# A change to a kernel

A Trainium2 kernel in Tile. Each change is traced through the code before it is run; then its result is given, and at the end why.

## The inputs

From the reference program:

~~~python
D_MODEL = 1024
BATCH = 1
SEQ = 1024
DEPTH = 1
CONV_WIDTH = D_MODEL // 2
RWKV_WIDTH = D_MODEL - CONV_WIDTH
RWKV_HEAD = 64
RWKV_HEADS = RWKV_WIDTH // RWKV_HEAD
CONV_K = 31
DECAY_LORA = 64
A_LORA = 64
GATE_LORA = 160
D_FF = 2816
FFN_CONV_K = 3
N_RWKV_IN = 3 * RWKV_WIDTH + DECAY_LORA + A_LORA + GATE_LORA
N_IN = 2 * CONV_WIDTH + N_RWKV_IN
RWKV_SPLITS = (RWKV_WIDTH, 2 * RWKV_WIDTH, 3 * RWKV_WIDTH,
               3 * RWKV_WIDTH + DECAY_LORA, 3 * RWKV_WIDTH + DECAY_LORA + A_LORA)
RMS_EPS = 1e-6
LN_EPS = 1e-5
LNX_EPS = 64e-5
kernel_name = 'hymba_conformer_rwkv7_convffn_adaln'
_drawn_inputs = setup_inputs
def setup_inputs(seed: int = 0) -> dict:
    key = jax.random.key(seed)
    ks = jax.random.split(key, 32)
    L = DEPTH
    nrm = lambda k, shape, s: jax.random.normal(k, shape, jnp.float32) * s
    return {
        'x': nrm(ks[0], (BATCH, SEQ, D_MODEL), 1.0),
        'c': nrm(ks[1], (BATCH, D_MODEL), 1.0),
        'ada_w': nrm(ks[2], (L, D_MODEL, 6 * D_MODEL), 0.5 * D_MODEL ** -0.5),
        'ada_b': nrm(ks[3], (L, 6 * D_MODEL), 0.02),
        'mix_pre_g': 1.0 + nrm(ks[4], (L, D_MODEL), 0.05),
        'mix_post_g': 1.0 + nrm(ks[5], (L, D_MODEL), 0.05),
        'w_in': nrm(ks[6], (L, D_MODEL, N_IN), D_MODEL ** -0.5),
        'conv_dw_w': nrm(ks[7], (L, CONV_K, CONV_WIDTH), CONV_K ** -0.5),
        'conv_dw_b': nrm(ks[8], (L, CONV_WIDTH), 0.02),
        'conv_ln_g': 1.0 + nrm(ks[9], (L, CONV_WIDTH), 0.05),
        'conv_ln_b': nrm(ks[10], (L, CONV_WIDTH), 0.02),
        'rwkv_mu': jax.random.uniform(ks[11], (L, N_RWKV_IN), jnp.float32),
        'w0': jax.random.uniform(ks[12], (L, RWKV_WIDTH), jnp.float32, minval=-5.0, maxval=1.0),
        'w2': nrm(ks[13], (L, DECAY_LORA, RWKV_WIDTH), 0.5 * DECAY_LORA ** -0.5),
        'a0': nrm(ks[14], (L, RWKV_WIDTH), 0.5),
        'a2': nrm(ks[15], (L, A_LORA, RWKV_WIDTH), 0.5 * A_LORA ** -0.5),
        'g2': nrm(ks[16], (L, GATE_LORA, RWKV_WIDTH), GATE_LORA ** -0.5),
        'k_k': 0.85 + nrm(ks[17], (L, RWKV_WIDTH), 0.05),
        'k_a': 1.0 + nrm(ks[18], (L, RWKV_WIDTH), 0.05),
        'r_k': nrm(ks[19], (L, RWKV_HEADS, RWKV_HEAD), 0.1),
        'lnx_g': 1.0 + nrm(ks[20], (L, RWKV_WIDTH), 0.05),
        'lnx_b': nrm(ks[21], (L, RWKV_WIDTH), 0.02),
        'w_out': nrm(ks[22], (L, D_MODEL, D_MODEL), D_MODEL ** -0.5),
        'ffn_pre_g': 1.0 + nrm(ks[23], (L, D_MODEL), 0.05),
        'ffn_post_g': 1.0 + nrm(ks[24], (L, D_MODEL), 0.05),
        'w_up': nrm(ks[25], (L, D_MODEL, 2 * D_FF), D_MODEL ** -0.5),
        'ffn_dw_w': nrm(ks[26], (L, FFN_CONV_K, 2 * D_FF), FFN_CONV_K ** -0.5),
        'ffn_dw_b': nrm(ks[27], (L, 2 * D_FF), 0.02),
        'w_down': nrm(ks[28], (L, D_FF, D_MODEL), D_FF ** -0.5),
    }
def setup_inputs(seed=0):
    import zlib
    import numpy as np
    out = dict(_drawn_inputs(seed))
    spreads = {}
    factors = {'mix_pre_g': 2.736,
     'mix_post_g': 3.394,
     'conv_dw_b': 7.297,
     'conv_ln_g': 15.844,
     'conv_ln_b': 38.348,
     'w2': 4.748,
     'k_k': 34.796,
     'k_a': 4.057,
     'lnx_g': 19.837,
     'lnx_b': 52.64,
     'ffn_pre_g': 2.963,
     'ffn_post_g': 4.189,
     'ffn_dw_b': 7.504}
    for name, (base, spread) in spreads.items():
        noise = np.random.default_rng([zlib.crc32(name.encode()), seed]).standard_normal(out[name].shape)
        drawn = base * np.exp(spread * noise) if base else spread * noise
        out[name] = __import__('jax').numpy.asarray(drawn.astype(out[name].dtype))
    for name, factor in factors.items():
        out[name] = (out[name] * factor).astype(out[name].dtype)
    return out
~~~

## The kernel

This version passes the check below. Lines that stand in the diff are not repeated here, as marked.

~~~python
import math
import numpy as np
import concourse.bass as bass
import concourse.tile as tile
from concourse import mybir
F32 = mybir.dt.float32
F32R = mybir.dt.float32r
AF = mybir.ActivationFunctionType
ALU = mybir.AluOpType
PSUM = bass.MemoryType.PSUM
DRAM = bass.MemoryType.DRAM
P = 128
D = 1024
T = 1024
HT = 512
NK = D // P
NC = HT // 64
CW = 512
NFF = 2816
NU = NFF // P
NM = 2 * NU
KC = 31
DEC = math.exp(-0.5)
_cols = {}
_n = 0
for _name, _k in (("c", 8), ("ada_b", 48), ("mix_pre_g", 8), ("mix_post_g", 8),
                  ("ffn_pre_g", 8), ("ffn_post_g", 8), ("conv_w", 4 * KC), ("conv_b", 4),
                  ("ln_g", 4), ("ln_b", 4), ("mu", 15), ("w0", 4), ("a0", 4), ("k_k", 4),
                  ("k_a", 4), ("r_k", 4), ("lnx_g", 4), ("lnx_b", 4), ("ffn_w", 3 * NM),
                  ("ffn_b", NM)):
    _cols[_name] = _n
    _n += _k
NPV = _n
_cc = {}
_m = 0
for _name, _k in (("ident", 128), ("bones", 128), ("cblk", 128), ("nmean", 128), ("m_mq", 64),
                  ("m_a", 64), ("m_off", 64), ("ones", 1), ("hind", 2), ("reset", 512)):
    _cc[_name] = _m
    _m += _k
NCC = _m
def constants():
    t = np.zeros((P, NCC), np.float32)
    i = np.arange(P)
    t[:, _cc["ident"]:_cc["ident"] + 128] = np.eye(P)
    blk = (i[:, None] // 64 == i[None, :] // 64).astype(np.float32)
    t[:, _cc["bones"]:_cc["bones"] + 128] = blk
    t[:, _cc["cblk"]:_cc["cblk"] + 128] = np.eye(P) - blk / 64
    t[:, _cc["nmean"]:_cc["nmean"] + 128] = -1.0 / CW
    s, u = i[:, None] % 64, np.arange(64)[None, :]
    t[:, _cc["m_mq"]:_cc["m_mq"] + 64] = u >= s
    t[:, _cc["m_a"]:_cc["m_a"] + 64] = u > s
    t[:, _cc["m_off"]:_cc["m_off"] + 64] = u // 16 > s // 16
    t[:, _cc["ones"]] = 1
    t[:64, _cc["hind"]] = 1
    t[64:, _cc["hind"] + 1] = 1
    t[:, _cc["reset"]:_cc["reset"] + 512] = (np.arange(512) % 64 != 0)
    return t
def build(nc, tc, I, O):
    V, S, G, TE = nc.vector, nc.scalar, nc.gpsimd, nc.tensor
    cp = tc.alloc_tile_pool(name="const", bufs=1)
    pv = cp.tile([P, NPV], F32, name="pv")
    nc.sync.dma_start(pv, I["pv"])
    cst = cp.tile([P, NCC], F32, name="cst")
    nc.scalar.dma_start(cst, I["cst"])
    w2a2 = cp.tile([P, 512], F32, name="w2a2")
    nc.scalar.dma_start(w2a2, I["w2a2"])
    g2t = cp.tile([P, 512], F32, name="g2t")
    nc.scalar.dma_start(g2t, I["g2a"])
    g2b = cp.tile([32, 512], F32, name="g2b")
    nc.scalar.dma_start(g2b, I["g2b"])
    def col(name, j=0, n=1):
        o = _cols[name] + j
        return pv[:, o:o + n]
    def cc(name, n):
        return cst[:, _cc[name]:_cc[name] + n]
    ident, bones, cblk, nmean = (cc(n, 128) for n in ("ident", "bones", "cblk", "nmean"))
    m_mq, m_a, m_off = (cc(n, 64) for n in ("m_mq", "m_a", "m_off"))
    ones, hind, reset = cc("ones", 1), cc("hind", 2), cc("reset", 512)
    eps = cp.tile([P, 4], F32, name="eps")
    for j, e in enumerate((1e-6, 1e-5, 64e-5, 0.0)):
        V.memset(eps[:, j:j + 1], e)
    EPS_RMS, EPS_LN, EPS_LNX, ZERO = (eps[:, j:j + 1] for j in range(4))
    om = cp.tile([P, 15], F32, name="om")
    V.tensor_scalar(om, col("mu", 0, 15), -1.0, 1.0, ALU.mult, ALU.add)
    oka = cp.tile([P, 4], F32, name="oka")
    V.tensor_scalar(oka, col("k_a", 0, 4), -1.0, 1.0, ALU.mult, ALU.add)
    sc = cp.tile([P, 8], F32, name="sc")
    S.activation(sc, col("c", 0, 8), AF.Silu, bias=ZERO)
    mod = cp.tile([P, 48], F32, name="mod")
    carry_q = cp.tile([P, 15], F32, name="carry_q")
    carry_u = cp.tile([P, 4, 30], F32, name="carry_u")
# ... lines 92 to 104 stand in the diff
        hi = wp.tile([P, n], F32R, name=f"wh_{name}", tag="wh")
        S.copy(hi, w)
        lo = wp.tile([P, n], F32R, name=f"wl_{name}", tag="wl")
        G.tensor_tensor(lo, w, hi.bitcast(F32), ALU.subtract)
        return hi, lo
    def split(hi, lo, src, hi_eng=None, lo_eng=None):
        if hi_eng is V:
            V.tensor_copy(hi, src)
        else:
            S.copy(hi, src)
        (lo_eng or V).tensor_tensor(lo, src, hi.bitcast(F32), ALU.subtract)
    def mm3(ps, w, x, first, last):
        (wh, wl), (xh, xl) = w, x
        TE.matmul(ps, wh, xh, start=first, stop=False)
# ... lines 119 to 156 stand in the diff
        for part in (1, 0):
            j = part * 8 + k
            w = wp.tile([P, 1024], F32, name=f"ada{j}", tag="w", bufs=2)
            nc.sync.dma_start(w, I["ada1"][2 * k + 1 - part])
            ps = bank(f"ada{j}")
            for kk in range(NK):
                TE.matmul(ps[:, 0:1], w[:, kk * P:(kk + 1) * P], sc[:, kk:kk + 1], start=kk == 0, stop=kk == NK - 1)
            V.tensor_tensor(mod[:, j:j + 1], ps[:, 0:1], col("ada_b", j), ALU.add)
            if part == 1:
                V.scalar_tensor_tensor(gm[:, k:k + 1], mod[:, j:j + 1], 1.0, col("mix_pre_g", k), ALU.add, ALU.mult)
    def modulate(x, rb, g, b, name):
        V.tensor_tensor(x, x, rb, ALU.mult)
        hh = hp.tile([P, HT], F32R, name=f"hh{name}", tag="hh")
        hl = hp.tile([P, HT], F32R, name=f"hl{name}", tag="hl")
        S.activation(hh, x, AF.Identity, scale=g, bias=b)
        G.tensor_scalar(x, x, g, b, ALU.mult, ALU.add)
        V.tensor_tensor(hl, x, hh.bitcast(F32), ALU.subtract)
        return hh, hl
# ... lines 175 to 183 stand in the diff
                else:
                    V.scalar_tensor_tensor(acc, w, sc[:, k:k + 1], acc, ALU.mult, ALU.add)
# ... lines 186 to 210 stand in the diff
            G.tensor_copy(q[:n, 0:1], carry_q[:n, j:j + 1])
        S.activation(q[:n, 1:], ps[:n], AF.Identity, scale=col("mu", j)[:n], bias=ZERO[:n])
        V.scalar_tensor_tensor(out, ps[:n], om[:n, j:j + 1], q[:n, 0:HT], ALU.mult, ALU.add)
        if half == 0:
            G.tensor_copy(carry_q[:n, j:j + 1], q[:n, HT:HT + 1])
# ... lines 216 to 224 stand in the diff
            G.tensor_copy(u[:, 0:30], carry_u[:, ct])
        V.tensor_tensor(u[:, 30:], pu, sg, ALU.mult)
        if half == 0:
# ... lines 228 to 239 stand in the diff
            V.tensor_scalar(acc, u[:, 0:HT], cw(0), col("conv_b", ct), ALU.mult, ALU.add)
            for k in range(1, KC):
# ... lines 242 to 261 stand in the diff
            nc.sync.dma_start(mixed[half][ct], accs[ct])
    def lora(h, half):
        la = rw.tile([P, HT], F32, name=f"la{half}", tag="la", bufs=1)
        shifted(in_tile(h, 8, f"la{half}"), half, 12, la)
        S.activation(la[:64], la[:64], AF.Tanh, bias=ZERO[:64])
        gd = rw.tile([P, HT], F32, name=f"gd{half}", tag="gd", bufs=1)
        shifted(in_tile(h, 9, f"gd{half}"), half, 13, gd)
        S.activation(gd, gd, AF.Sigmoid, bias=ZERO)
        ge = rw.tile([32, HT], F32, name=f"ge{half}", tag="ge", bufs=1)
        shifted(in_tile(h, 0, f"ge{half}", 32), half, 14, ge, 32)
        S.activation(ge, ge, AF.Sigmoid, bias=ZERO[:32])
        return la, gd, ge
    H0, H1 = slice(0, 64), slice(64, 128)
    def half_ops(f):
        f(H0, 0)
        f(H1, 1)
    def rwkv_pair(h, half, p, lo):
        la, gd, ge = lo
        n = f"{half}{p}"
        mt = lambda tag, bufs=1: rw.tile([P, HT], F32, name=f"{tag}{n}", tag=tag, bufs=bufs)
        k_ = mt("k")
        shifted(in_tile(h, 10 + 3 * p, f"k{n}"), half, 4 + p, k_)
        v_ = mt("v")
        shifted(in_tile(h, 11 + 3 * p, f"v{n}"), half, 8 + p, v_)
        r_ = mt("r")
        shifted(in_tile(h, 12 + 3 * p, f"r{n}"), half, p, r_)
        ps = bank(f"w{n}")
        TE.matmul(ps, w2a2[0:64, p * P:(p + 1) * P], la[0:64], start=True, stop=True)
        cs = mt("cs")
        S.activation(cs, ps, AF.Sigmoid, bias=col("w0", p))
        V.tensor_tensor_scan(cs, reset, cs, 0.0, ALU.mult, ALU.add)
        ep = rw.tile([P, NC, 65], F32, name=f"ep{n}", tag="ep", bufs=2)
        G.memset(ep[:, :, 0:1], 1.0)
        cs3 = cs.rearrange("p (c t) -> p c t", c=NC)
        S.activation(ep[:, :, 1:65], cs3, AF.Exp, scale=-DEC, bias=ZERO)
        einv = mt("einv")
        S.activation(einv, cs, AF.Exp, scale=DEC, bias=ZERO)
        e3, eprev = ep[:, :, 1:65], ep[:, :, 0:64]
        v3 = lambda t: t.rearrange("p (c t) -> p c t", c=NC)
        ps = bank(f"a{n}")
# ... lines 302 to 310 stand in the diff
        S.activation(m_, a_, AF.Identity, scale=col("k_a", p), bias=oka[:, p:p + 1])
        G.tensor_tensor(m_, m_, k_, ALU.mult)
        knew = m_
        rkp = wk.tile([P, NC, 3, 64], F32, name=f"rkp{n}", tag="rkp", bufs=2)
        bk = wk.tile([P, NC, 2, 64], F32, name=f"bk{n}", tag="bk", bufs=1)
        G.tensor_tensor(rkp[:, :, 0, :], v3(r_), e3, ALU.mult)
        half_ops(lambda r, hh: V.tensor_tensor(rkp[r, :, 1 + hh, :], v3(kkn)[r], eprev[r], ALU.mult))
        half_ops(lambda r, hh: V.tensor_tensor(bk[r, :, 1 - hh, :], v3(knew)[r], v3(einv)[r], ALU.mult))
        V.scalar_tensor_tensor(a_, a_, -1.0, kkn, ALU.mult, ALU.mult)
        half_ops(lambda r, hh: V.tensor_tensor(bk[r, :, hh, :], v3(a_)[r], v3(einv)[r], ALU.mult))
        V.scalar_tensor_tensor(r_, r_, col("r_k", p), knew, ALU.mult, ALU.mult)
        ps = bank(f"bo{n}")
        TE.matmul(ps, bones, r_, start=True, stop=True)
        bv = mt("bv", 2)
        V.tensor_tensor(bv, ps, v_, ALU.mult)
        at = wk.tile([P, NC, 64], F32, name=f"at{n}", tag="at", bufs=1)
        mq = wk.tile([P, NC, 2, 64], F32, name=f"mq{n}", tag="mq", bufs=2)
        bmask = lambda m, r, k: m[r].unsqueeze(1).broadcast_to([m[r].shape[0], k, 64])
# ... lines 329 to 369 stand in the diff
        pt = wk.tile([P, NC, 64], F32, name=f"ptl{n}", tag="pt", bufs=1)
# ... lines 371 to 377 stand in the diff
            nx = wk.tile([P, NC, 64], F32, name=f"wt{n}_{st}", tag="wt", bufs=3)
            V.tensor_tensor(nx, hb, dd[:, 1], ALU.add)
            cur = nx
# ... lines 381 to 393 stand in the diff
        for t_ in (zv, uv):
            S.copy(t_[H1, :, 0, :], vb[H1])
            S.copy(t_[H0, :, 1, :], vb[H0])
        if half == 0:
            V.memset(zv[H0, 0, 0, :], 0.0)
# ... lines 399 to 417 stand in the diff
            elif half == 0:
                V.scalar_tensor_tensor(carry_s[:, p], gps[:, 0:64], ep[:, c, 64:65], zp, ALU.mult, ALU.add)
            for r, hh in ((H0, 0), (H1, 1)):
# ... lines 421 to 431 stand in the diff
        TE.matmul(gb, g2t[:, p * P:(p + 1) * P], gd, start=True, stop=False)
        TE.matmul(gb, g2b[:, p * P:(p + 1) * P], ge, start=False, stop=True)
        V.scalar_tensor_tensor(ys, ys, col("lnx_b", p), gb, ALU.add, ALU.mult)
        nc.sync.dma_start(mixed[half][4 + p], ys)
    mixed = [[dr.tile([P, HT], F32, name=f"mx{half}_{k}") for k in range(8)] for half in range(2)]
    for half in range(2):
# ... lines 438 to 456 stand in the diff
    V.scalar_tensor_tensor(gf, mod[:, 32:40], 1.0, col("ffn_pre_g", 0, 8), ALU.add, ALU.mult)
    gpf = cp.tile([P, 8], F32, name="gpf")
    V.tensor_tensor(gpf, mod[:, 40:48], col("ffn_post_g", 0, 8), ALU.mult)
    x1d = [[dr.tile([P, HT], F32, name=f"x1{half}_{k}") for k in range(8)] for half in range(2)]
# ... lines 461 to 467 stand in the diff
            split(hh, hl, t)
            ins.append((hh, hl))
# ... lines 470 to 479 stand in the diff
    def residual(ms, half):
        rb = bcast(rstd(sumsq(ms, f"m{half}"), f"m{half}", ones, 1, 1.0 / D, EPS_RMS), f"m{half}", 1)
        for k in range(8):
            x = load_x(half, k, "xr")
            V.scalar_tensor_tensor(ms[k], ms[k], gpm[:, k:k + 1], rb, ALU.mult, ALU.mult)
            V.tensor_tensor(ms[k], ms[k], x, ALU.add)
# ... lines 486 to 504 stand in the diff
            G.tensor_copy(z[:, 0:2], carry_z[:, m])
# ... lines 506 to 512 stand in the diff
        V.scalar_tensor_tensor(a, z[:, 0:HT], fw(0), a, ALU.mult, ALU.add)
        return a
    def up(h, half, fa):
        acts = []
        for j in range(NU):
            g_ = up_tile(h, half, j, fa)
            S.activation(g_, g_, AF.Silu, bias=ZERO)
            v_ = up_tile(h, half, NU + j, fa)
            V.tensor_tensor(g_, g_, v_, ALU.mult)
            ah = fa.tile([P, HT], F32R, name=f"ah{half}_{j}", tag="ah", bufs=NU)
            al = fa.tile([P, HT], F32R, name=f"al{half}_{j}", tag="al", bufs=NU)
            split(ah, al, g_)
# ... lines 525 to 551 stand in the diff
    fa = tc.alloc_tile_pool(name="fa", bufs=1, reuse_waits="tile")
    r0 = residual(m0, 0)
    m1 = out_proj(1)
    h = ffn_in(0, m0, r0)
    r1 = residual(m1, 1)
# ... lines 557 to 563 stand in the diff
def layout(inp):
    a = {k: np.asarray(v) for k, v in inp.items()}
    c = np.ascontiguousarray
    vec = lambda v: v.reshape(-1, P).T
    mu = a["rwkv_mu"][0]
    mu = np.concatenate([vec(mu[:1664 + 128]), np.pad(mu[1792:], (0, 96)).reshape(P, 1)], 1)
    taps = lambda w: w.reshape(w.shape[0], -1, P).transpose(2, 1, 0).reshape(P, -1)
    pv = np.concatenate([
        vec(a["c"][0]), vec(a["ada_b"][0]), vec(a["mix_pre_g"][0]), vec(a["mix_post_g"][0]),
        vec(a["ffn_pre_g"][0]), vec(a["ffn_post_g"][0]), taps(a["conv_dw_w"][0]),
        vec(a["conv_dw_b"][0]), vec(a["conv_ln_g"][0]), vec(a["conv_ln_b"][0]), mu,
        vec(a["w0"][0]), vec(a["a0"][0]), vec(a["k_k"][0]), vec(a["k_a"][0]),
        vec(a["r_k"][0].reshape(-1)), vec(a["lnx_g"][0]), vec(a["lnx_b"][0]),
        taps(a["ffn_dw_w"][0]), vec(a["ffn_dw_b"][0])], 1)
    mt = lambda w: w.reshape(w.shape[0] // P, P, -1, P).transpose(2, 1, 0, 3).reshape(-1, P, w.shape[0])
    w_in = a["w_in"][0]
    cols = []
    for t in range(4):
        cols += [t, 4 + t]
    cols += [20, 21]
    for p in range(4):
        cols += [12 + p, 16 + p, 8 + p]
    win = mt(w_in[:, :22 * P])[cols]
    winl = w_in[:, 22 * P:].reshape(8, P, 32).transpose(1, 0, 2).reshape(P, 256)
    ada = a["ada_w"][0]
    am = mt(ada[:, :2048])
    ada1 = am[[j for k in range(8) for j in (8 + k, k)]]
    ada2 = ada[:, 2048:].reshape(8, P, 4, 2, HT).transpose(2, 3, 0, 1, 4)
    return {
        "pv": c(pv), "cst": constants(),
        "w2a2": c(np.concatenate([a["w2"][0], a["a2"][0]], 0)),
        "g2a": c(a["g2"][0][:128]), "g2b": c(a["g2"][0][128:]),
# ... lines 596 to 602 stand in the diff
    from concourse.bass_utils import run_bass_kernel_spmd
    arrays = layout(inputs)
    nc = bacc.Bacc("TRN2", target_bir_lowering=False, num_devices=1)
    I = {n: nc.dram_tensor(n, a.shape, mybir.dt.from_np(a.dtype), kind="ExternalInput").ap() for n, a in arrays.items()}
    O = {"out": nc.dram_tensor("out", (2, 8, P, HT), F32, kind="ExternalOutput").ap()}
    with tile.TileContext(nc) as tc:
        build(nc, tc, I, O)
    r = run_bass_kernel_spmd(nc, [arrays], core_ids=[0])
    o = np.asarray(r.results[0]["out"])
    return np.ascontiguousarray(o.transpose(0, 3, 1, 2).reshape(1, T, D))
~~~

## The check

Each version is built for the chip and then run in the instruction-level simulator with its race detector on. The run must end, and the outputs must be finite and agree with the reference within bounds. A version can fail by a data race, a semaphore race, a deadlock, NaN or inf, wrong values, a read of memory that it has not written, or a refusal by the build. The simulator fills memory that was never written with NaN and refuses most reads of bytes that still belong to an earlier tile. Tile gives a tile its slot at its first write; tiles of one tag take their slots in the order in which the code first writes them, while other ready work may be reordered; a deadlock over slots is found when the kernel is built. The race detector takes semaphore waits and drains, with what follows from them, as order. Queue order serves between TensorE's matmuls and transposes, except in the row-tile case below; on another engine it does not order a compute instruction's write after an earlier compute instruction's read, whatever the distance. It also counts as data races, when nothing orders them, two engines on one PSUM bank and 32-partition quadrant, reads included; two matmuls from different row tiles of one tiling mode into one bank and quadrant; and two Pool instructions in which different Q7 cores both read or both write the same 16 partitions, the cores being counted from each operand's start partition. A wait on an engine's compute instruction covers its earlier compute instructions. Most reads of SBUF or PSUM bytes last written under another tensor's name are refused, padding included.

## Change 1, to the kernel above

~~~diff
--- before.py
+++ after.py
@@ -92,13 +92,12 @@
     carry_z = cp.tile([P, NM, 2], F32, name="carry_z")
     carry_s = cp.tile([P, 4, 64], F32, name="carry_s")
     ps_pool = tc.alloc_tile_pool(name="ps", bufs=8, space=PSUM)
-    def bank(name):
-        return ps_pool.tile([P, 512], F32, name=name, tag="b")
+    def bank(name, tag="s", bufs={"m": 3, "s": 2, "w": 1, "c": 1, "y": 1}):
+        return ps_pool.tile([P, 512], F32, name=name, tag=tag, bufs=bufs[tag])
     wp = tc.alloc_tile_pool(name="w", bufs=3)
     dr = tc.alloc_tile_pool(name="dr", bufs=1, space=DRAM)
-    gp = tc.alloc_tile_pool(name="g", bufs=18)
-    def slot(name, n=HT):
-        return gp.tile([P, n], F32, name=name, tag="g")
+    def slot(pool, tag, name, n=HT, bufs=1):
+        return pool.tile([P, n], F32, name=f"{tag}_{name}", tag=tag, bufs=bufs)
     def weight(src, name, n=1024):
         w = wp.tile([P, n], F32, name=f"w_{name}", tag="w", bufs=2)
         nc.sync.dma_start(w, src)
@@ -119,38 +118,40 @@
         TE.matmul(ps, wh, xl, start=False, stop=False)
         TE.matmul(ps, wl, xh, start=False, stop=last)
     hp = tc.alloc_tile_pool(name="hp", bufs=8)
-    def load_x(half, k, name="x"):
-        t = slot(f"{name}{half}_{k}")
+    xp = tc.alloc_tile_pool(name="xp", bufs=1)
+    def load_x(half, k, name="x", pool=xp, bufs=2):
+        t = slot(pool, "x", f"{name}{half}_{k}", bufs=bufs)
         nc.sync.dma_start(t, I["xT"][half, k])
         return t
-    def rstd(acc, name, rhs, nh, scale, epsv, guard=None):
+    def rstd(acc, name, rhs, nh, scale, epsv, guard=None, tag="x"):
         cps = bank(f"c_{name}")
         for tt in range(4):
             TE.matmul(cps[:, tt * nh:(tt + 1) * nh], acc[:, tt * P:(tt + 1) * P], rhs, start=True, stop=True)
-        r = cp.tile([P, 4 * nh], F32, name=f"r_{name}", tag="rs", bufs=8)
+        r = cp.tile([P, 4 * nh], F32, name=f"r_{name}", tag=f"rs{tag}", bufs=2)
         S.activation(r, cps[:, :4 * nh], AF.Sqrt, bias=epsv, scale=scale)
         if guard is not None:
             V.tensor_scalar_max(r, r, guard)
         V.reciprocal(r, r)
         return r
-    def bcast(r, name, nh):
+    def bcast(r, name, nh, rx=None):
         rb = bank(f"rb_{name}")
         if nh > 1:
-            rx = slot(f"rx_{name}").rearrange("p (a j) -> p a j", a=4)
+            rx = rx.rearrange("p (a j) -> p a j", a=4)
             V.tensor_copy(rx.rearrange("p a (h j) -> p (a h) j", h=nh), r.unsqueeze(2).broadcast_to([P, 4 * nh, P // nh]))
         for tt in range(4):
             lt = rx[:, tt] if nh > 1 else r[:, tt:tt + 1].broadcast_to([P, P])
             TE.matmul(rb[:, tt * P:(tt + 1) * P], lt, ident, start=True, stop=True)
         return rb
     def sumsq(tiles, name):
-        acc = slot(f"sa_{name}")
+        acc = slot(xp, "xa", name)
         for k, t in enumerate(tiles):
-            sq = acc if k == 0 else slot(f"sq_{name}{k}")
+            sq = acc if k == 0 else slot(xp, "sq", f"{name}{k}", bufs=2)
             S.activation(sq, t, AF.Square, bias=ZERO)
             if k:
                 V.tensor_tensor(acc, acc, sq, ALU.add)
         return acc
-    x0 = [load_x(0, k) for k in range(NK)]
+    x0p = tc.alloc_tile_pool(name="x0p", bufs=1)
+    x0 = [load_x(0, k, pool=x0p, bufs=8) for k in range(NK)]
     rx0 = rstd(sumsq(x0, "x0"), "x0", ones, 1, 1.0 / D, EPS_RMS)
     gm = cp.tile([P, 8], F32, name="gm")
     for k in range(NK):
@@ -175,9 +176,9 @@
     def ada_rest(g):
         ps = bank(f"adr{g}")
         for z in range(2):
-            acc = slot(f"adacc{g}{z}")
+            acc = slot(cv, "ctmp", f"adacc{g}{z}", bufs=3)
             for k in range(NK):
-                w = wp.tile([P, HT], F32, name=f"ad{g}{z}_{k}", tag="w", bufs=2)
+                w = slot(cv, "ctmp", f"ad{g}{z}_{k}", bufs=3)
                 nc.sync.dma_start(w, I["ada2"][g, z, k])
                 if k == 0:
                     V.tensor_scalar(acc, w, sc[:, 0:1], None, ALU.mult)
@@ -186,25 +187,24 @@
             for m in range(4):
                 TE.matmul(ps[:, 4 * z + m:4 * z + m + 1], acc[:, m * P:(m + 1) * P], ones, start=True, stop=True)
         V.tensor_tensor(mod[:, 16 + 8 * g:24 + 8 * g], ps[:, 0:8], col("ada_b", 16 + 8 * g, 8), ALU.add)
-    rw = tc.alloc_tile_pool(name="rw", bufs=1)
-    wk = tc.alloc_tile_pool(name="wk", bufs=1)
-    sd = [dr.tile([P, 2, HT], F32, name=f"sd{i}") for i in range(4)]
-    zero = slot("zero")
+    cv = tc.alloc_tile_pool(name="cv", bufs=1, side="right")
+    sd = [dr.tile([2, 2, NC, 64, 64], F32, name=f"sd{i}") for i in range(4)]
+    zero = slot(cv, "ctmp", "zero", bufs=3)
     V.memset(zero, 0.0)
     for i in range(4):
         for j in range(2):
-            nc.scalar.dma_start(sd[i][:, j, :], zero)
+            nc.sync.dma_start(sd[i][j].rearrange("h c r t -> (h c r t)").rearrange("(p f) -> p f", p=P), zero)
     def in_tile(h, m, name, n=P):
         if n == P:
             hi, lo = weight(I["w_in"][m], name)
         else:
             hi, lo = weight(I["w_inl"], name, n * NK)
-        ps = bank(f"p_{name}")
+        ps = bank(f"p_{name}", "m")
         for k in range(NK):
             mm3(ps[:n], (hi[:, k * n:(k + 1) * n], lo[:, k * n:(k + 1) * n]), h[k], k == 0, k == NK - 1)
         return ps
     def shifted(ps, half, j, out, n=P):
-        q = slot(f"q{half}_{j}", HT + 1)
+        q = slot(rw, "q", f"{half}_{j}", HT + 1, bufs=2)
         if half == 0:
             G.memset(q[:n, 0:1], 0.0)
         else:
@@ -216,9 +216,9 @@
     def glu(h, half, ct):
         pu = in_tile(h, 2 * ct, f"u{half}_{ct}")
         pg = in_tile(h, 2 * ct + 1, f"ug{half}_{ct}")
-        sg = slot(f"usg{half}_{ct}")
+        sg = slot(cv, "ctmp", f"u{half}_{ct}", bufs=3)
         S.activation(sg, pg, AF.Sigmoid, bias=ZERO)
-        u = slot(f"glu{half}_{ct}", 30 + HT)
+        u = slot(cv, "glu", f"{half}_{ct}", 30 + HT, bufs=4)
         if half == 0:
             G.memset(u[:, 0:30], 0.0)
         else:
@@ -228,12 +228,12 @@
             G.tensor_copy(carry_u[:, ct], u[:, HT:HT + 30])
         return u
     def conv(u, half, ct):
-        acc = slot(f"cacc{half}_{ct}")
+        acc = slot(cv, "cacc", f"{half}_{ct}", bufs=4)
         cw = lambda k: col("conv_w", ct * KC + k)
         if ct == 3:
             S.activation(acc, u[:, 0:HT], AF.Identity, scale=cw(0), bias=col("conv_b", ct))
             for k in range(1, KC):
-                t = slot(f"ct{half}_{k}")
+                t = slot(cv, "ctmp", f"{half}_{k}", bufs=3)
                 S.activation(t, u[:, k:k + HT], AF.Identity, scale=cw(k), bias=ZERO)
                 G.tensor_tensor(acc, acc, t, ALU.add)
         else:
@@ -242,20 +242,20 @@
                 V.scalar_tensor_tensor(acc, u[:, k:k + HT], cw(k), acc, ALU.mult, ALU.add)
         return acc
     def conv_norm(accs, half):
-        s = slot(f"cs{half}")
+        s = slot(cv, "ctmp", f"s{half}", bufs=3)
         V.tensor_tensor(s, accs[0], accs[1], ALU.add)
         V.tensor_tensor(s, s, accs[2], ALU.add)
         V.tensor_tensor(s, s, accs[3], ALU.add)
         mean = bank(f"cm{half}")
         TE.matmul(mean, nmean, s, start=True, stop=True)
-        s2 = slot(f"cs2{half}")
+        s2 = slot(cv, "ctmp", f"s2{half}", bufs=3)
         for ct in range(4):
             V.tensor_tensor(accs[ct], accs[ct], mean, ALU.add)
-            sq = s2 if ct == 0 else slot(f"csq{half}_{ct}")
+            sq = s2 if ct == 0 else slot(cv, "ctmp", f"sq{half}_{ct}", bufs=3)
             S.activation(sq, accs[ct], AF.Square, bias=ZERO)
             if ct:
                 G.tensor_tensor(s2, s2, sq, ALU.add)
-        rb = bcast(rstd(s2, f"cv{half}", ones, 1, 1.0 / CW, EPS_LN), f"cv{half}", 1)
+        rb = bcast(rstd(s2, f"cv{half}", ones, 1, 1.0 / CW, EPS_LN, tag="c"), f"cv{half}", 1)
         for ct in range(4):
             V.tensor_tensor(accs[ct], accs[ct], rb, ALU.mult)
             S.activation(accs[ct], accs[ct], AF.Silu, scale=col("ln_g", ct), bias=col("ln_b", ct))
@@ -302,9 +302,9 @@
         TE.matmul(ps, w2a2[64:128, p * P:(p + 1) * P], la[64:128], start=True, stop=True)
         a_ = mt("a")
         S.activation(a_, ps, AF.Sigmoid, bias=col("a0", p))
-        sq = slot(f"ksq{n}")
+        sq = slot(rw, "t", f"ksq{n}", bufs=2)
         S.activation(sq, k_, AF.Square, scale=col("k_k", p), bias=ZERO)
-        rb = bcast(rstd(sq, f"kk{n}", hind, 2, 1.0, ZERO, guard=1e-12), f"kk{n}", 2)
+        rb = bcast(rstd(sq, f"kk{n}", hind, 2, 1.0, ZERO, guard=1e-12, tag="k"), f"kk{n}", 2, slot(rw, "t", f"kx{n}", bufs=2))
         kkn = mt("kkn")
         V.scalar_tensor_tensor(kkn, k_, col("k_k", p), rb, ALU.mult, ALU.mult)
         m_ = mt("m")
@@ -329,41 +329,40 @@
         for c in range(0, NC, 4):
             cs4 = slice(c, c + 4)
             for r, hh, o in ((H0, 0, H1), (H1, 1, H0)):
-                ps = bank(f"s{n}_{c}{hh}").rearrange("p (c x t) -> p c x t", c=4, x=2)
+                ps = bank(f"s{n}_{c}{hh}", "w").rearrange("p (c x t) -> p c x t", c=4, x=2)
                 for d in range(4):
                     TE.matmul(ps[:, d], bk[r, c + d], rkp[r, c + d, 0:2 + hh:1 + hh, :], start=True, stop=True)
                 V.tensor_tensor(mq[:, cs4, hh, :], ps[:, :, 0, :], bmask(m_mq, slice(0, P), 4), ALU.mult)
                 V.tensor_tensor(at[r, cs4], ps[r, :, 1, :], bmask(m_a, r, 4), ALU.mult)
                 V.tensor_tensor(rkp[o, cs4, 1 + hh, :], ps[o, :, 1, :], bmask(m_a, o, 4), ALU.mult)
-        sa = dr.tile([P, NC, 64], F32, name=f"sa{n}", tag="sa", bufs=2)
-        nc.gpsimd.dma_start(sa, at)
+        sa = dr.tile([2, NC, 64, 64], F32, name=f"sa{n}", tag="sa", bufs=2)
+        for r, hh in ((H0, 0), (H1, 1)):
+            nc.sync.dma_start(sa[hh].rearrange("c s t -> s c t"), at[r])
         ab = wk.tile([64, 16, 16], F32, name=f"ab{n}", tag="ab", bufs=1)
-        sa5 = sa.rearrange("(h b s) c (e t) -> h b e c s t", h=2, b=4, e=4)
-        for hh in range(2):
-            for b in range(4):
-                nc.gpsimd.dma_start(ab[hh * 32 + b * 8:hh * 32 + b * 8 + 8], sa5[hh, b, b])
+        sa5 = sa.rearrange("h c (b s) (e t) -> b e (h c) s t", b=4, e=4)
+        for b in range(4):
+            nc.sync.dma_start(ab[b * 16:b * 16 + 16], sa5[b, b])
         dm = wk.tile([64, 2, 16, 16], F32, name=f"dm{n}", tag="dm", bufs=1)
         V.memset(dm[:, 0], 0.0)
         V.memset(dm[:, 0].rearrange("p a b -> p (a b)")[:, 0:256:17], 1.0)
         for s_ in range(15):
-            tm = wk.tile([64, 64], F32, name=f"dt{n}_{s_}", tag="dtmp", bufs=2)
+            tm = wk.tile([64, 64], F32, name=f"dt{n}_{s_}", tag="dtmp", bufs=1)
             nr, ncol = 15 - s_, s_ + 1
             tv = tm[:, :nr * ncol].rearrange("p (a b) -> p a b", a=nr)
             V.tensor_tensor(tv, ab[:, s_, s_ + 1:16].unsqueeze(2).broadcast_to([64, nr, ncol]),
                             dm[:, 0, s_, 0:ncol].unsqueeze(1).broadcast_to([64, nr, ncol]), ALU.mult)
             V.tensor_tensor(dm[:, 0, s_ + 1:16, 0:ncol], dm[:, 0, s_ + 1:16, 0:ncol], tv, ALU.add)
         V.tensor_copy(dm[:, 1].rearrange("p s t -> p t s"), dm[:, 0])
-        sdi = sd[p]
+        dd = wk.tile([P, 2, NC, 64], F32, name=f"dd{n}", tag="dd", bufs=1)
         for x in range(2):
-            sx = sdi[:, x, :].rearrange("(h b r) (c e t) -> h b e c r t", h=2, b=4, e=4, c=NC)
-            for hh in range(2):
-                for b in range(4):
-                    nc.gpsimd.dma_start(sx[hh, b, b], dm[hh * 32 + b * 8:hh * 32 + b * 8 + 8, x])
-        dd = wk.tile([P, 2, NC, 64], F32, name=f"dd{n}", tag="dd", bufs=1)
-        nc.gpsimd.dma_start(dd.rearrange("p x c t -> p x (c t)"), sdi)
+            sx = sd[p][x].rearrange("h c (b r) (e t) -> b e (h c) r t", b=4, e=4)
+            for b in range(4):
+                nc.sync.dma_start(sx[b, b], dm[b * 16:b * 16 + 16, x])
+            for r, hh in ((H0, 0), (H1, 1)):
+                nc.sync.dma_start(dd[r, x], sd[p][x, hh].rearrange("c r t -> r c t"))
         G.tensor_tensor(at, at, bmask(m_off, slice(0, P), NC), ALU.mult)
         RW = (H0, H1)
-        pb = bank(f"pt{n}").rearrange("p (c t) -> p c t", c=NC)
+        pb = bank(f"pt{n}", "w").rearrange("p (c t) -> p c t", c=NC)
         for c in range(NC):
             for r in RW:
                 TE.matmul(pb[r, c], at[r, c], dd[r, 0, c], start=True, stop=True)
@@ -371,7 +370,7 @@
         S.copy(pt, pb)
         cur = dd[:, 1]
         for st in range(3):
-            hb = bank(f"hn{n}_{st}").rearrange("p (c t) -> p c t", c=NC)
+            hb = bank(f"hn{n}_{st}", "w").rearrange("p (c t) -> p c t", c=NC)
             for c in range(NC):
                 for r in RW:
                     TE.matmul(hb[r, c], pt[r, c], cur[r, c], start=True, stop=True)
@@ -381,13 +380,13 @@
         wt = cur
         bkt = wk.tile([P, NC, P], F32, name=f"bkt{n}", tag="bkt", bufs=1)
         for c in range(0, NC, 4):
-            tb = bank(f"tb{n}_{c}").rearrange("p (c j) -> p c j", c=4)
+            tb = bank(f"tb{n}_{c}", "w").rearrange("p (c j) -> p c j", c=4)
             for d in range(4):
                 TE.transpose(out=tb[:, d], in_=bk[:, c + d].rearrange("p x t -> p (x t)"), identity=ident)
             S.copy(bkt[:, c:c + 4], tb)
         uv = wk.tile([P, NC, 2, 64], F32, name=f"uv{n}", tag="uv", bufs=1)
-        zv = wk.tile([P, NC, 2, 64], F32, name=f"zv{n}", tag="zv", bufs=2)
-        vb = bank(f"vb{n}").rearrange("p (c i) -> p c i", c=NC)
+        zv = wk.tile([P, NC, 2, 64], F32, name=f"zv{n}", tag="zv", bufs=1)
+        vb = bank(f"vb{n}", "w").rearrange("p (c i) -> p c i", c=NC)
         for c in range(NC):
             TE.matmul(vb[H1, c], v_[H0, c * 64:(c + 1) * 64], cblk[H0, 0:64], start=True, stop=True)
             TE.matmul(vb[H0, c], v_[H1, c * 64:(c + 1) * 64], cblk[H1, 64:128], start=True, stop=True)
@@ -399,19 +398,19 @@
             V.memset(zv[H1, 0, 1, :], 0.0)
         else:
             half_ops(lambda r, hh: S.copy(zv[r, 0, hh, :], carry_s[r, p]))
-        yb = bank(f"y{n}").rearrange("p (c t) -> p c t", c=NC)
+        yb = bank(f"y{n}", "y").rearrange("p (c t) -> p c t", c=NC)
         for c in range(NC):
-            rps = bank(f"rh{n}_{c}")
+            rps = bank(f"rh{n}_{c}", "c")
             half_ops(lambda r, hh: TE.matmul(rps[r, 0:64], rkp[:, c, 1 + hh, :], zv[:, c, hh, :], start=True, stop=True))
-            rs = wk.tile([P, 64], F32, name=f"rs{n}_{c}", tag="rsb", bufs=2)
+            rs = wk.tile([P, 64], F32, name=f"rs{n}_{c}", tag="rsb", bufs=1)
             V.tensor_copy(rs, rps[:, 0:64])
-            ups = bank(f"u{n}_{c}")
+            ups = bank(f"u{n}_{c}", "c")
             half_ops(lambda r, hh: TE.matmul(ups[r, 0:64], wt[r, c], rs[r], start=True, stop=True))
             S.copy(uv[H0, c, 0, :], ups[H0, 0:64])
             V.tensor_copy(uv[H1, c, 1, :], ups[H1, 0:64])
             zp = wk.tile([P, 64], F32, name=f"zp{n}_{c}", tag="zp", bufs=2)
             half_ops(lambda r, hh: S.activation(zp[r], zv[r, c, hh, :], AF.Identity, scale=ep[r, c, 64:65], bias=ZERO[r]))
-            gps = bank(f"g{n}_{c}")
+            gps = bank(f"g{n}_{c}", "c")
             half_ops(lambda r, hh: TE.matmul(gps[r, 0:64], bkt[:, c, r], uv[:, c, hh, :], start=True, stop=True))
             if c + 1 < NC:
                 half_ops(lambda r, hh: V.scalar_tensor_tensor(zv[r, c + 1, hh, :], gps[r, 0:64], ep[r, c, 64:65], zp[r], ALU.mult, ALU.add))
@@ -421,11 +420,11 @@
                 TE.matmul(yb[r, c], uv[:, c, hh, :], mq[:, c, hh, :], start=True, stop=False)
                 TE.matmul(yb[r, c], zv[r, c, hh, :], rkp[r, c, 0, :], start=False, stop=True)
         ybf = yb.rearrange("p c t -> p (c t)")
-        ysq = slot(f"ysq{n}")
+        ysq = slot(rw, "yt", f"q{n}")
         S.activation(ysq, ybf, AF.Square, bias=ZERO)
-        ys = slot(f"ys{n}")
+        ys = slot(rw, "ys", f"{n}", bufs=1)
         S.copy(ys, ybf)
-        rb = bcast(rstd(ysq, f"y{n}", hind, 2, 1.0 / 64, EPS_LNX), f"y{n}", 2)
+        rb = bcast(rstd(ysq, f"y{n}", hind, 2, 1.0 / 64, EPS_LNX, tag="y"), f"y{n}", 2, slot(rw, "yt", f"x{n}"))
         V.tensor_tensor(ys, ys, rb, ALU.mult)
         V.scalar_tensor_tensor(ys, ys, col("lnx_g", p), bv, ALU.mult, ALU.add)
         gb = bank(f"gt{n}")
@@ -438,19 +437,25 @@
         if half == 0:
             xs, r = x0, rx0
         else:
-            r = rstd(sumsq((load_x(1, k, "xs") for k in range(NK)), "x1"), "x1", ones, 1, 1.0 / D, EPS_RMS)
+            r = r1
             xs = (load_x(1, k) for k in range(NK))
         rb = bcast(r, f"x{half}", 1)
         h = [modulate(x, rb, gm[:, k:k + 1], mod[:, k:k + 1], f"{half}_{k}") for k, x in enumerate(xs)]
+        if half == 0:
+            x0p.release()
+            rw = tc.alloc_tile_pool(name="rw", bufs=1, reuse_waits="tile")
+            wk = tc.alloc_tile_pool(name="wk", bufs=1)
         glus = [glu(h, half, ct) for ct in range(4)]
         lo = lora(h, half)
-        accs = []
         for p in range(4):
             rwkv_pair(h, half, p, lo)
-            accs.append(conv(glus[p], half, p))
-            if p % 2 == 0:
-                ada_rest(2 * half + p // 2)
+        accs = [conv(glus[p], half, p) for p in range(4)]
+        if half == 0:
+            r1 = rstd(sumsq((load_x(1, k, "xs") for k in range(NK)), "x1"), "x1", ones, 1, 1.0 / D, EPS_RMS)
         conv_norm(accs, half)
+        if half == 0:
+            for g in range(4):
+                ada_rest(g)
     gpm = cp.tile([P, 8], F32, name="gpm")
     V.tensor_tensor(gpm, mod[:, 16:24], col("mix_post_g", 0, 8), ALU.mult)
     gf = cp.tile([P, 8], F32, name="gf")
@@ -461,7 +466,7 @@
     def out_proj(half):
         ins = []
         for k in range(8):
-            t = slot(f"mx{half}_{k}")
+            t = slot(xp, "x", f"mx{half}_{k}", bufs=2)
             nc.sync.dma_start(t, mixed[half][k])
             hh = hp.tile([P, HT], F32R, name=f"oh{half}{k}", tag="hh")
             hl = hp.tile([P, HT], F32R, name=f"ol{half}{k}", tag="hl")
@@ -470,10 +475,10 @@
         ms = []
         for m in range(8):
             hi, lo = weight(I["w_out"][m], f"o{half}{m}")
-            ps = bank(f"o{half}{m}")
+            ps = bank(f"o{half}{m}", "m")
             for k in range(8):
                 mm3(ps, (hi[:, k * P:(k + 1) * P], lo[:, k * P:(k + 1) * P]), ins[k], k == 0, k == 7)
-            t = slot(f"m{half}_{m}")
+            t = slot(mo, "mo", f"{half}_{m}", bufs=8)
             S.copy(t, ps)
             ms.append(t)
         return ms
@@ -486,19 +491,19 @@
             nc.sync.dma_start(x1d[half][k], ms[k])
         return rstd(sumsq(ms, f"f{half}"), f"f{half}", ones, 1, 1.0 / D, EPS_RMS)
     def load_x1(half, k, name):
-        t = slot(f"{name}{half}_{k}")
+        t = slot(xp, "x", f"{name}{half}_{k}", bufs=2)
         nc.sync.dma_start(t, x1d[half][k])
         return t
     def ffn_in(half, ms, r):
         rb = bcast(r, f"f{half}", 1)
-        xs = ms if half == 0 else (load_x1(half, k, "xf") for k in range(8))
+        xs = (load_x1(half, k, "xf") for k in range(8))
         return [modulate(x, rb, gf[:, k:k + 1], mod[:, 24 + k:25 + k], f"f{half}_{k}") for k, x in enumerate(xs)]
     def up_tile(h, half, m, fa):
         hi, lo = weight(I["w_up"][m], f"up{half}{m}")
-        ps = bank(f"up{half}{m}")
+        ps = bank(f"up{half}{m}", "m")
         for k in range(8):
             mm3(ps, (hi[:, k * P:(k + 1) * P], lo[:, k * P:(k + 1) * P]), h[k], k == 0, k == 7)
-        z = slot(f"z{half}_{m}", HT + 2)
+        z = slot(fa, "z", f"{half}_{m}", HT + 2, bufs=2)
         if half == 0:
             G.memset(z[:, 0:2], 0.0)
         else:
@@ -506,7 +511,7 @@
         S.copy(z[:, 2:], ps)
         if half == 0:
             G.tensor_copy(carry_z[:, m], z[:, HT:HT + 2])
-        a = slot(f"za{half}_{m}")
+        a = slot(fa, "za", f"{half}_{m}", bufs=3)
         fw = lambda k: col("ffn_w", 3 * m + k)
         S.activation(a, ps, AF.Identity, scale=fw(2), bias=col("ffn_b", m))
         V.scalar_tensor_tensor(a, z[:, 1:HT + 1], fw(1), a, ALU.mult, ALU.add)
@@ -525,27 +530,25 @@
             acts.append((ah, al))
         return acts
     def down(acts, half):
-        pss = [bank(f"d{half}{m}") for m in range(8)]
-        for k in range(NU):
-            hi, lo = weight(I["w_down"][k], f"dn{half}{k}")
-            for m in range(8):
-                mm3(pss[m], (hi[:, m * P:(m + 1) * P], lo[:, m * P:(m + 1) * P]), acts[k], k == 0, k == NU - 1)
         fs = []
         for m in range(8):
-            t = slot(f"f{half}_{m}")
-            (S.copy if m % 2 else V.tensor_copy)(t, pss[m])
+            ps = bank(f"d{half}{m}", "m")
+            for j, (k0, k1) in enumerate(((0, 8), (8, 16), (16, NU))):
+                n = (k1 - k0) * P
+                hi, lo = weight(I["w_down"][m, :, k0 * P:k1 * P], f"dn{half}{m}{j}", n)
+                for k in range(k0, k1):
+                    o = (k - k0) * P
+                    mm3(ps, (hi[:, o:o + P], lo[:, o:o + P]), acts[k], k == 0, k == NU - 1)
+            t = slot(mo, "mo", f"f{half}_{m}", bufs=8)
+            S.copy(t, ps)
             fs.append(t)
         rb = bcast(rstd(sumsq(fs, f"d{half}"), f"d{half}", ones, 1, 1.0 / D, EPS_RMS), f"d{half}", 1)
         for k in range(8):
             V.scalar_tensor_tensor(fs[k], fs[k], gpf[:, k:k + 1], rb, ALU.mult, ALU.mult)
             V.tensor_tensor(fs[k], fs[k], load_x1(half, k, "xo"), ALU.add)
             nc.sync.dma_start(O["out"][half, k], fs[k])
-    gpm = cp.tile([P, 8], F32, name="gpm")
-    V.tensor_tensor(gpm, mod[:, 16:24], col("mix_post_g", 0, 8), ALU.mult)
-    gf = cp.tile([P, 8], F32, name="gf")
-    V.scalar_tensor_tensor(gf, mod[:, 32:40], 1.0, col("ffn_pre_g", 0, 8), ALU.add, ALU.mult)
-    gpf = cp.tile([P, 8], F32, name="gpf")
-    V.tensor_tensor(gpf, mod[:, 40:48], col("ffn_post_g", 0, 8), ALU.mult)
+    cv.release()
+    mo = tc.alloc_tile_pool(name="mo", bufs=1, side="right", reuse_waits="tile")
     m0 = out_proj(0)
     wk.release()
     rw.release()
@@ -557,7 +560,7 @@
     down(up(h, 0, fa), 0)
     h = ffn_in(1, m1, r1)
     down(up(h, 1, fa), 1)
-    for pool in (fa, hp, gp, dr, wp):
+    for pool in (fa, mo, xp, hp, dr, wp):
         pool.release()
     ps_pool.release()
     cp.release()
@@ -596,7 +599,7 @@
         "xT": c(a["x"][0].T.reshape(8, P, 2, HT).transpose(2, 0, 1, 3)),
         "ada1": c(ada1), "ada2": c(ada2), "w_in": c(win), "w_inl": c(winl),
         "w_out": c(mt(a["w_out"][0])), "w_up": c(mt(a["w_up"][0])),
-        "w_down": c(a["w_down"][0].reshape(NU, P, D)),
+        "w_down": c(mt(a["w_down"][0])),
     }
 def kernel(**inputs):
     import concourse.bacc as bacc
~~~

### Trace

1. Hunks in order.
 - `bank`: five PSUM tags, m 3, s 2, w 1, c 1, y 1.
 - `slot(pool, tag, ...)` replaces pool `g`.
 - `xp` holds x 2, xa 1, sq 2; `x0p` holds 8 tiles; r tiles get tags rsx, rsc, rsk, rsy, 2 each; `bcast` takes `rx`.
 - `ada_rest` and the conv parts move to right-side pool `cv` (ctmp 3, glu 4, cacc 4).
 - `sd` and `sa` get head-and-chunk-major DRAM layouts; the DMAs move to sync.
 - `dtmp`, `rsb` and `zv` drop to one buffer.
 - `rw` and `wk` open after `x0p.release()`; conv, r1 and all four `ada_rest` calls move to the end of the half.
 - `out_proj` and `down` write pool `mo`; `ffn_in` reloads from `x1d`; `down` loops m outside k, with `w_down` laid out by `mt`; the duplicate gpm, gf, gpf go.

2. PSUM count: 3+2+1+1+1 = 8 tiles of 512 fp32, 2 KiB each: exactly the eight banks the Trainium skill's PSUM page gives.

3. Can tag s (2) deadlock? In a pair: `w`, read by the sigmoid; `a`, read by the next; `c_kk`, read by the Sqrt; `rb_kk`, read into `kkn`; `bo`, read into `bv`; later `c_y`, `rb_y`, `gt`. `V.tensor_tensor(ys, ys, rb, ALU.mult)` precedes `gb`. At most two live. In `conv_norm` the last read of `mean` comes in the ct loop, ahead of `rstd`. `rb_x1` is held while modulates wait for hh slots; those are freed by half 0's `in_tile` matmuls, whose s needs all come earlier in code. No cycle.

4. Tags w, c, y with one bank. For s{n}, four matmuls from rows H0 fill all 512 columns on 128 partitions, then V reads three times; the hh=1 tile uses rows H1 and the same bank. Do two row tiles collide? The second tile gets its slot only when the V reads have finished, and those wait on the first matmuls: ordered by semaphores. `pt`, `hn`, `tb`, `vb` each end in a copy or add before the next. In c, rps is read by `V.tensor_copy(rs, ...)`, ups by S and V, gps by the zv update; c=0, 3 and 6 are alike. At half 1, c=7, gps has no reader, and the next writer is a K=128 matmul like it, so TensorE order serves. For y, `S.copy(ys, ybf)` and the Square free it before the next pair.

5. SBUF is near the limit, so bytes per partition, padded to 32.
 - const: pv 443*4→1792, cst 1219*4→4896, three LoRA tiles 6144, small ones (eps, om, oka, sc, mod) 352, carries 64+480+352+1024, gm 32, rs tags 256, gpm/gf/gpf 96: 15488.
 - wp 8192+12288+12288 = 32768; hp 2*8*2048 = 32768; xp 10240. Left base 91264.
 - rw: q 4160, la/gd/ge 6144, k/v/r 6144, cs 2048, ep 4160, einv 2048, a 2048, t 4096, kkn 2048, m 2048, bv 4096, yt 2048, ys 2048: 43136.
 - wk: rkp 12288, bk 4096, at 2048, mq 8192, ab 1024, dm 2048, dtmp 256, dd 4096, pt 2048, wt 6144, bkt 4096, uv 4096, zv 4096, rsb 256, zp 512: 55296.
 - cv: 6144 + 4*2176 + 8192 = 23040.
 Total 212736 against about 212,800: under 100 bytes spare. It fits on the printed tiles.

6. Later peak: fa = 4160+6144+2*22*2048 = 100416; mo 16384; base 91264: 208064, fits. `fa` ends at 191680, above the start of the old `cv` at about 189,800; `fa` and `mo` both carry `reuse_waits="tile"`. `rw` covers the 16384 bytes of `x0p` and has it too; `wk` starts 43136 above, past them.

7. DRAM index maps. `sa[hh]` as "c s t -> s c t" is [64, 8, 64], as `at[r]`. `sa5[b, b]` is [16, 16, 16], with (h c) mergeable (strides 8*4096 and 4096), landing in `ab[b * 16:b * 16 + 16]`: partition b*16+h*8+c. For b=0: 0–15; b=3: 48–63; all 64 written. The solve works per partition, so the order is free. `sx[b, b]` takes dm rows under the same map back to [h, c, b*16+r, b*16+t]. `dd[r, x]` reads "c r t -> r c t", giving partition h*64+r, columns c, t: the old content. Is each byte of `sd` written before dd reads it? `zero` is [128, 512] = 65536 elements, and `sd[i][j]` has 2*8*64*64 = 65536. Yes; the off-diagonal blocks stay zero.

8. Does sync queue order matter? The Trainium skill's DMA page says one queue does not order a write against a later read; the completion semaphore does. `sd` and `sa` are Tile tiles, so Tile inserts those waits, and also the one before the in-place `G.tensor_tensor(at, at, ...)`. Descriptor counts are far below 65,535.

9. ctmp (3): in `ada_rest` w0 is written first, then acc, then w1; w2 takes w0's slot after V read it. In `conv_norm` s dies after the mean matmul; s2 plus sq remain. In conv each t dies at the Pool add. cacc half 1 follows the half 0 DMAs to `mixed`.

10. rsx (2): rx0, r_x1; then r_m0, r_f0; r_m1 takes r_m0's slot, and r_f1 that of r_f0, after `ffn_in(0, ...)`, which precedes `residual(m1, 1)`. r_d0 takes r_m1's. yt (1): ysq dies at the `c_y` matmuls, before rx is written. No loop.

11. mo (8): m1 needs m0 free; `residual(m0, 0)` finishes with the x1d DMAs and sumsq, and `ffn_in` now loads `x1d` instead of m0. The x tag rotates two loads, each consumed in its own k step. up/down: half 1 acts wait for down(0), which is earlier. Closed.

12. `w_down`: `mt` gives [8, 128, 2816] with column k*128+j. Slices 0:1024, 1024:2048, 2048:2816; for k=21, o = 5*128 = 640, inside n=768. Start at k=0 and stop at k=21 in one bank: the same sum.

13. Moved reads: all 32 further mod columns, 16 to 47, are written by `ada_rest(0..3)` in half 0, before gpm and gf. r1 is set in half 0 and read in half 1. gpm, gf, gpf are still defined before `residual`. `carry_u` is written in glu half 0. `rw` is bound before lora calls `shifted`. Release order on the left, fa, xp, hp, wp, is a stack.

14. Weighing: no fault found. The riskiest new access is the `ab`/`sd` round trip under the new partition map, closed by `sx[b, b], dm[b * 16:b * 16 + 16, x]` inverting the load. The SBUF margin is thin, under 100 bytes; a refusal for space is the likeliest failure. The forecast is that the version passes.

Verdict before the run: it passes the check (chance of passing: 77 in 100).

### Result

The version passed the check.

## Why change 1 passed

A near version deadlocked:

~~~text
DeadlockException: Deadlock detected!
Tile z_0_1_7724 (needed by I-7725, InstMemset from kernel.py::508) is waiting for a slot of tag 'z' of pool 'fa' (bufs=2); all of that tag's slots are held by z_0_0_7640, z_0_22_7680.
Tile x_xr1_2_7548 (needed by I-7549, InstDMACopy from kernel.py::124) is waiting for a slot of tag 'x' of pool 'xp' (bufs=2); all of that tag's slots are held by x_xr1_0_7538, x_xr1_1_7543.
Tile mo_1_0_7216 (needed by I-7217, InstTensorCopy from kernel.py::482) is waiting for a slot of tag 'mo' of pool 'mo' (bufs=8); all of that tag's slots are held by mo_0_0_6792, mo_0_1_6825, mo_0_2_6858, mo_0_3_6891, mo_0_4_6924, mo_0_5_6957, mo_0_6_6990, mo_0_7_7023.
[cut]
~~~

From that version to this one:

~~~diff
--- before.py
+++ after.py
@@ -497,5 +497,5 @@
     def ffn_in(half, ms, r):
         rb = bcast(r, f"f{half}", 1)
-        xs = ms if half == 0 else (load_x1(half, k, "xf") for k in range(8))
+        xs = (load_x1(half, k, "xf") for k in range(8))
         return [modulate(x, rb, gf[:, k:k + 1], mod[:, 24 + k:25 + k], f"f{half}_{k}") for k, x in enumerate(xs)]
     def up_tile(h, half, m, fa):
~~~

The change shrinks the storage for `out_proj` results to eight slots (`mo`, `bufs=8`), while the code runs `m1 = out_proj(1)` before `h = ffn_in(0, m0, r0)`. It holds because `xs = (load_x1(half, k, "xf") for k in range(8))` makes `ffn_in` reload from `x1d`. The last uses of m0 are then in `residual(m0, 0)` (the `x1d` DMAs and `sumsq`), which precedes `out_proj(1)`.

The near version kept `xs = ms if half == 0`. Its message says mo_1_0 waits while mo_0_0 to mo_0_7 hold all eight slots. By the code, those wait for `modulate` in `ffn_in`. That needs `hh` slots (`hp`, `bufs=8`), held by the `oh1` tiles until the matmuls of `out_proj(1)` end. Those matmuls need PSUM tag m (3 buffers), drained by `S.copy(t, ps)` into `mo` slots: a cycle. The hh and m links come from the code; the message prints the mo wait, and its z and x lines are likely downstream stalls.

The deciding rule, slots of one tag granted in the order of first writes, comes from the stated check and the code. The old kernel had the same `ms` line, but its pool `g` had 18 slots, so m0 and m1 (16) fitted together.

The trace in hindsight. Step 11 decided it: "m1 needs m0 free", closed by `residual(m0, 0)` and the reload from `x1d`. It does not spell out the cycle through the `hh` slots and PSUM tag m, and step 14 calls the `ab`/`sd` round trip the riskiest access instead.

Recounted: base 91264; rw 43136, wk 55296, cv 23040, total 212736 against about 212,800, so under 100 bytes spare; later peak 208064.

Step 5 rests on the printed tiles only, as it says. The pass settles that the build found space and that the simulator met no fault in the new DRAM maps. It settles nothing about the chip.

To carry over. When a change gives a result tag exactly one round of slots and the next round is written before a later consumer of the first, find each old tile's last read in code order. Check that it precedes the new writes, or that it waits in no way for those writes or for work behind them.
